# A change to a kernel

A Trainium2 kernel in Tile. Each change is traced through the code before it is run; then its result is given, and at the end why.

## The inputs

From the reference program:

~~~python
D_MODEL = 1024
BATCH = 1
SEQ = 256
DEPTH = 1
DEC_BATCH = 1
DEC_SEQ = 2048
PAST_LEN = 128
GRID_W = 64
WIN_ROWS = 8
WIN_COLS = 16
NA_HEADS = 8
NA_HEAD_DIM = D_MODEL // 16
NA_WIDTH = NA_HEADS * NA_HEAD_DIM
F_GROUPS = 8
F_GROUP_DIM = D_MODEL // 16
F_WIDTH = F_GROUPS * F_GROUP_DIM
MIX_WIDTH = NA_WIDTH + F_WIDTH
IN_WIDTH = 4 * NA_WIDTH + 2 * F_WIDTH
Q_BLOCK_COLS = 16
N_COL_BLOCKS = GRID_W // Q_BLOCK_COLS
K_SLAB_COLS = 2 * Q_BLOCK_COLS
RMS_EPS = 1e-6
NEG_INF = -1e30
kernel_name = 'hybrid_na_fourier_encoder'
_drawn_inputs = setup_inputs
def setup_inputs(seed: int = 0) -> dict:
    key = jax.random.key(seed)
    ks = jax.random.split(key, 12)
    f32 = jnp.float32
    nrm = lambda k, shp: jax.random.normal(k, shp, f32)
    return {
        'x_prompt': nrm(ks[0], (BATCH, SEQ, D_MODEL)),
        'x_sample': nrm(ks[1], (DEC_BATCH, DEC_SEQ, D_MODEL)),
        'w_in': nrm(ks[2], (DEPTH, D_MODEL, IN_WIDTH)) * D_MODEL ** -0.5,
        'rpb': nrm(ks[3], (DEPTH, NA_HEADS, 2 * WIN_ROWS - 1, 2 * WIN_COLS - 1)) * 0.5,
        'w_fourier': nrm(ks[4], (DEPTH, F_WIDTH, F_WIDTH)) * F_WIDTH ** -0.5,
        'b_fourier': nrm(ks[5], (DEPTH, F_WIDTH)) * 0.01,
        'g_pre': 1.0 + 0.1 * nrm(ks[6], (DEPTH, D_MODEL)),
        'g_na': 1.0 + 0.1 * nrm(ks[7], (DEPTH, NA_WIDTH)),
        'g_f': 1.0 + 0.1 * nrm(ks[8], (DEPTH, F_WIDTH)),
        'w_out': nrm(ks[9], (DEPTH, MIX_WIDTH, D_MODEL)) * MIX_WIDTH ** -0.5,
        'g_post': 1.0 + 0.1 * nrm(ks[10], (DEPTH, D_MODEL)),
    }
def setup_inputs(seed=0):
    import zlib
    import numpy as np
    out = dict(_drawn_inputs(seed))
    spreads = {}
    factors = {'b_fourier': 7.811}
    for name, (base, spread) in spreads.items():
        noise = np.random.default_rng([zlib.crc32(name.encode()), seed]).standard_normal(out[name].shape)
        drawn = base * np.exp(spread * noise) if base else spread * noise
        out[name] = __import__('jax').numpy.asarray(drawn.astype(out[name].dtype))
    for name, factor in factors.items():
        out[name] = (out[name] * factor).astype(out[name].dtype)
    return out
~~~

## The kernel

This version passes the check below. Parts that the changes do not touch are left out, as marked.

~~~python
from collections import deque
from contextlib import ExitStack
import numpy as np
import concourse.bacc as bacc
import concourse.bass as bass
import concourse.tile as tile
from concourse import mybir
from concourse.bass_utils import run_bass_kernel_spmd
F32 = mybir.dt.float32
F32R = mybir.dt.float32r
AF = mybir.ActivationFunctionType
ALU = mybir.AluOpType
PSUM = bass.MemoryType.PSUM
DRAM = bass.MemoryType.DRAM
TP, TS = 256, 2048
T = TP + TS
D = 1024
KC = 8
NA = 512
EPS = 1e-6
# ... lines 21 to 26 stand in the diff
YS = 0
FN = 4
YB = 3
# ... lines 30 to 36 stand in the diff
WB = 2
EB = 3
MEND = 59
SQ = 288
MJ = 0
SJ = 1
LASTN = 3
TD = 6
MAN = {mybir.EngineType.Activation, mybir.EngineType.DVE, mybir.EngineType.Pool, mybir.EngineType.SP}
def constants():
    c = {}
    c["ident"] = np.eye(128, dtype=np.float32)
    n1 = np.arange(128)
    f1 = np.zeros((128, 128))
# ... lines 51 to 57 stand in the diff
    for g in range(16):
        for kl in range(4):
            k1 = 4 * g + kl
            for k2 in range(16):
                if k1:
                    k = k1 + 128 * k2
                elif k2 < 8:
                    k = 128 * k2
                else:
                    k = 64 + 128 * (k2 - 8)
                co = np.cos(2 * np.pi * ((n2 * k) % 2048) / 2048) * nrm
                si = np.sin(2 * np.pi * ((n2 * k) % 2048) / 2048) * nrm
                ca = k2 * 4 + kl
                cb = 64 + ca
                r0 = (kl * 2) * 16 + n2
                r1 = (kl * 2 + 1) * 16 + n2
                if k1:
                    d[r0, g, ca] = co
                    d[r1, g, ca] = -si
# ... lines 77 to 84 left out
    dn[:16, 0] = ((-1.0) ** n2) * nrm
    c["dnyq"] = dn
# ... lines 87 to 89 left out
    f256 = np.concatenate([np.cos(ang), np.sin(ang)], axis=1) / np.sqrt(256 * 64)
    c["f256"] = f256.reshape(4, 2, 32, 258).transpose(0, 2, 1, 3).reshape(128, 2, 258)
    f = np.arange(64)
    sl = np.arange(32)
    cs = np.zeros((128, 2, 64))
    c32 = np.zeros((128, 4, 96))
    for b in range(2):
        rows, cols = slice(64 * b, 64 * b + 64), slice(32 * b, 32 * b + 32)
        ang = 2 * np.pi * ((f[:, None] * sl[None, :]) % 64) / 64
        cs[rows, 0, cols] = np.cos(ang)
        cs[rows, 1, cols] = np.where(sl == 0, 0.0, np.sin(ang))
        for x in range(4):
            for r in range(3):
                c32[rows, x, 32 * r + 4 * (2 * x + b)] = (-1.0) ** f
    c["cs"] = cs
    c["c32"] = c32
    cm = np.zeros((128, 2, 40))
    for p in range(128):
        cc = 31 - p % 32
        for b in range(2):
            qc = 32 * b + cc
            ws = min(max(qc - 8, 0), 48)
            kc = 24 * b + np.arange(40)
            cm[p, b] = np.where((kc >= ws) & (kc < ws + 16), 0.0, BIG)
    c["cmask"] = cm.reshape(128, 80)
    rm = np.zeros((128, 11))
    for p in range(128):
        rr = p // 32
        i = np.arange(11)
        rm[p] = np.where((i - rr >= 0) & (i - rr < 8), 0.0, BIG)
    c["rmask"] = rm
    return {k: np.ascontiguousarray(v.astype(np.float32)) for k, v in c.items()}
def layout(inp):
# ... lines 123 to 129 stand in the diff
    a["wz"] = np.stack([m[:, :, h * 128:(h + 1) * 128].transpose(1, 0, 2) for m in (zf, za, k, q) for h in range(4)])
    rpb = inp["rpb"][0]
    rp = np.zeros((4, 8, 12, 79), rpb.dtype)
    for rr in range(4):
        rp[rr, :, :, 24:55] = rpb[:, 3 - rr:15 - rr, :]
    cols = np.arange(32)[:, None] + np.arange(40)[None, :]
    tt = np.stack([rp[:, :, :, cols + s] for s in (8, 0)])
    a["tt"] = tt.reshape(2, 4, 4, 2, 12, 32, 40).transpose(2, 1, 5, 0, 3, 4, 6).reshape(4, 128, 2, 2, 480)
    a["wf"] = inp["w_fourier"][0].reshape(4, 128, 512).transpose(1, 0, 2)
    a["bf"] = inp["b_fourier"][0].reshape(4, 128).T
    a["gpre"] = inp["g_pre"][0].reshape(KC, 128).T
    a["gmix"] = np.concatenate([inp["g_na"][0], inp["g_f"][0]]).reshape(8, 128).T
    a["wo"] = inp["w_out"][0].reshape(2, 4, 128, D)
    a["gpost"] = inp["g_post"][0].reshape(1, D)
    return {k: np.ascontiguousarray(v) for k, v in a.items()}
def pbc(ap, n=128):
    return bass.AP(tensor=ap.tensor, offset=ap.offset, ap=[[0, n]] + [list(d) for d in ap.ap[1:]])
def newton(nc, y, s, t):
    if y.shape[-1] == 1:
        nc.vector.scalar_tensor_tensor(out=t, in0=y, scalar=s, in1=y, op0=ALU.mult, op1=ALU.mult)
    else:
# ... lines 151 to 165 stand in the diff
    nc.tensor.matmul(out, ll, rh, start=False, stop=last)
def build(tc, A, O):
    nc = tc.nc
    es = ExitStack()
    es.enter_context(tc.manual_schedule(engines={mybir.EngineType.PE}))
    cst = es.enter_context(tc.tile_pool(name="cst", bufs=1))
    dr = es.enter_context(tc.tile_pool(name="dr", bufs=1, space=DRAM))
    qD = dr.tile([4, 128, T], F32, name="qD")
    kD = dr.tile([4, 128, T], F32, name="kD")
    vD = dr.tile([2, 36, 32, 512], F32, name="vD")
# ... lines 176 to 183 stand in the diff
    ident = cst.tile([128, 128], F32, name="ident")
    ones = cst.tile([128, 1], F32, name="ones")
    nc.vector.memset(ones, 1.0)
# ... lines 187 to 197 stand in the diff
    cm = cst.tile([128, 2, 40], F32, name="cm")
    rmask = cst.tile([128, 11], F32, name="rmask")
    pf = ExitStack()
    gp = es.enter_context(tc.tile_pool(name="gp", bufs=NG))
    ph = ExitStack()
    hp = ph.enter_context(tc.tile_pool(name="hp", bufs=1))
    st = ph.enter_context(tc.tile_pool(name="st", bufs=2))
    ps = es.enter_context(tc.tile_pool(name="ps", bufs=3, space=PSUM))
    mmc = [0]
    def mmt(n):
# ... lines 208 to 350 stand in the diff
        mm3(nc, pz, f1h, f1l, uh, ul, True, True)
# ... lines 352 to 363 stand in the diff
            o = st.tile([128, 512], F32, tag="f", name="uo", bufs=3)
# ... lines 365 to 444 stand in the diff
        r = []
        for j in range(2):
            z = gt([128, 2, 512], F32, "zg")
            for i in range(2):
                g8 = (gq * 4 + 2 * j + i) * 8
                nc.sync.dma_start(z[:, i, :], ZD[g8:g8 + 8].rearrange("o n c -> (o n) c"))
            r += [z[:, 0, :], z[:, 1, :]]
        return r
    def load_d(j):
        return load([128, 8, 128], A["d2"][:, 8 * j:8 * j + 8, :], "d2")
    zgs = [load_z(0)]
    d2 = [load_d(0)]
    zgs.append(load_z(1))
    d2.append(load_d(1))
    ph.close()
    kp = es.enter_context(tc.tile_pool(name="kp", bufs=2, side="right"))
    tp = es.enter_context(tc.tile_pool(name="tp", bufs=1, side="right"))
    jl = es.enter_context(tc.tile_pool(name="jl", bufs=3, side="right"))
    pq_ = ExitStack()
    sqp = pq_.enter_context(tc.tile_pool(name="sqp", bufs=1, side="right"))
    sqs = sqp.tile([128, T], F32, name="sqs")
    ab = pf.enter_context(tc.tile_pool(name="ab", bufs=1))
    ptb = [ps.tile([128, 512], F32, tag="t", name="ptb", bufs=2) for i in range(2)]
    for x in ptb:
        nc.vector.memset(x, 0.0)
    pg = ExitStack()
    sm = pg.enter_context(tc.tile_pool(name="smF", bufs=1))
    f256 = sm.tile([128, 2, 258], F32, name="f256")
    nc.sync.dma_start(f256, A["f256"])
# ... lines 474 to 476 left out
    nc.sync.dma_start(cs2, A["cs"])
    c32 = sm.tile([128, 4, 96], F32, name="c32")
    nc.sync.dma_start(c32, A["c32"])
    wf = sm.tile([128, 4, 512], F32, name="wf")
    nc.sync.dma_start(wf, A["wf"])
    AB = []
    for m in range(2):
        AB.append([ab.tile([128, 2, NCOL], F32R, name=f"ab{x}{m}") for x in "hl"])
    a32 = ab.tile([96, NCOL], F32R, name="a32")
    AC = [[x[:, c % 2] for x in AB[c // 2]] for c in range(4)]
    def split_ps(dh, dl, src):
        nc.scalar.copy(dh, src)
        nc.vector.tensor_tensor(out=dl, in0=src, in1=dh.bitcast(F32), op=ALU.subtract)
    def dft(p, c, pairs):
        sts = [(p[32 * r:32 * r + 32], slice(256, 512, 8)) for r in range(3)] if c == 4 else \
            [(p, slice(c * 128, c * 128 + 128))]
        for out, cols in sts:
            for x, (z, d) in enumerate(pairs):
                nc.tensor.matmul(out, z[:, cols], d, start=x == 0, stop=x == len(pairs) - 1)
    def split_ab(c, view, p):
        if c < 4:
            split_ps(view(AC[c][0]), view(AC[c][1]), p)
        else:
            nc.scalar.copy(view(a32), p)
            lo = view(a32[64:96])
            nc.vector.tensor_tensor(out=lo, in0=p[64:96], in1=lo.bitcast(F32), op=ALU.subtract)
    def stage2(gq, zg, c):
# ... lines 504 to 506 left out
        p = ps.tile([np_, 4, 64], F32, tag="c" if x else "b", name="pab", bufs=1 if x else 2)
# ... lines 508 to 511 left out
        if gq == 0:
            p = ps.tile([np_, 1], F32, tag="a", name="pny")
            dft(p, c, [(zg[0], dnyq[:, m:m + 1])])
            split_ab(c, lambda a: a[:, 1024:1025], p)
        if gq == 2:
            p = ps.tile([np_, 129], F32, tag="a", name="pup")
# ... lines 518 to 521 left out
    def pq(m):
        h = gt([128, 2, 512], F32R, "pqh")
        l = gt([128, 2, 512], F32R, "pql")
        for c in range(2):
            p = ps.tile([128, 512], F32, tag="a", name="ppq")
# ... lines 527 to 529 left out
        PQ.append((h, l))
    def pq32():
        p = ps.tile([96, 512], F32, tag="a", name="ppq")
        for c in range(4):
            nc.tensor.matmul(p, c32[:, c], wf[:, c], start=c == 0, stop=c == 3)
        nc.scalar.copy(w32, p)
        nc.vector.tensor_tensor(out=w32[32:64], in0=p[32:64], in1=w32[32:64].bitcast(F32), op=ALU.subtract)
    for gq in range(4):
        for c in range(5):
            stage2(gq, zgs[gq], c)
        if gq < 2:
            zgs.append(load_z(gq + 2))
# ... lines 542 to 545 left out
    pg.close()
    KQ = T // 4
    def load_k(pr):
        kh = kp.tile([128, T], F32R, tag="kh", name="kh")
        kl = kp.tile([128, T], F32R, tag="kl", name="kl")
        return kh, kl
    def fetch_k(kk, pr, x):
        ts = slice(x * (T // 2), (x + 1) * (T // 2))
        nc.sync.dma_start(kk[1][:, ts].bitcast(F32), kD[pr, :, ts])
    def split_k(kk, x):
        ts = slice(x * KQ, (x + 1) * KQ)
        nc.scalar.copy(kk[0][:, ts], kk[1][:, ts].bitcast(F32))
        nc.gpsimd.tensor_tensor(out=kk[1][:, ts], in0=kk[1][:, ts].bitcast(F32), in1=kk[0][:, ts].bitcast(F32),
                                op=ALU.subtract)
    def load_t(pr):
        tt = tp.tile([128, 2, 2, 480], F32, tag="tt", name="tt")
        return tt, [(tt, A["tt"][pr])]
    def mask_t(tt, b, h):
        v = tt[:, b, h].rearrange("p (i x) -> p i x", x=40)
        nc.gpsimd.tensor_tensor(out=v, in0=cm[:, b].unsqueeze(1).to_broadcast([128, 12, 40]), in1=v,
                                op=ALU.subtract)
    def mask_i(ti, tt, b, h):
        nc.gpsimd.tensor_tensor(out=ti[:, b, h].rearrange("p (i x) -> p i x", x=40),
                                in0=tt[:, b, h, :440].rearrange("p (i x) -> p i x", x=40),
                                in1=rmask.unsqueeze(2).to_broadcast([128, 11, 40]), op=ALU.add)
    vmain = {}
    def get_v(pr, key):
        if (pr, key) not in vmain:
            t = jl.tile([128, 2, 128], F32, tag="vm", name="vm", bufs=6)
            blk = key % 9
            nc.sync.dma_start(t, vD[:, 4 * blk:4 * blk + 4, :, pr * 128:pr * 128 + 128]
                              .rearrange("b r c e -> (r c) b e"))
            vmain[pr, key] = t
        return vmain[pr, key]
    def units_of(pr):
        units = []
        for rb in ORDER:
            if rb == 0:
                g = dict(k0=0, nr=4, t0=4, blks=[0])
            elif rb == 1:
                g = dict(k0=4, nr=8, t0=4, blks=[1, 2])
            elif rb == 8:
                g = dict(k0=28, nr=8, t0=0, blks=[7 + 9, 8 + 9])
            else:
                g = dict(k0=4 * rb - 4, nr=11, t0=0, blks=[rb - 1, rb, rb + 1])
            g["rb"] = rb
            g["pr"] = pr
            for b in range(2):
                units.append((g, b))
        return units
    def prep(g):
        rb, pr = g["rb"], g["pr"]
        cs = slice(pr * 128, pr * 128 + 128)
        ts = slice(rb * 256, rb * 256 + 256)
        qh = jl.tile([128, 256], F32R, tag="qh", name="qh", bufs=3)
        ql = jl.tile([128, 256], F32R, tag="ql", name="ql", bufs=3)
        nc.sync.dma_start(ql.bitcast(F32), qD[pr, :, ts])
        g["qh"], g["ql"] = qh, ql
        g["v"] = [get_v(pr, x) for x in g["blks"]]
        ve = jl.tile([88, 2, 128], F32, tag="ve", name="ve", bufs=3)
        for b in range(2):
            c0 = 0 if b == 0 else 24
            nc.sync.dma_start(ve[:8 * g["nr"], b, :], vD[1 - b, g["k0"]:g["k0"] + g["nr"], c0:c0 + 8, cs])
        g["ve"] = ve
        za = jl.tile([128, 256], F32, tag="za", name="za", bufs=3)
        nc.sync.dma_start(za, zD[1, cs, ts])
        g["za"] = za
    def split_q(g):
        qh, ql = g["qh"], g["ql"]
        nc.scalar.copy(qh, ql.bitcast(F32))
        nc.gpsimd.tensor_tensor(out=ql, in0=ql.bitcast(F32), in1=qh.bitcast(F32), op=ALU.subtract)
    U = [units_of(pr) for pr in range(4)]
# ... lines 618 to 632 left out
    wo1 = [[gt([128, 2, 512], F32R, "wo1") for c in range(4)] for n in range(2)]
    for n in range(2):
        for c in range(4):
            nc.sync.dma_start(wo1[n][c].bitcast(F32),
                              woD[1, :, c, :, n * 512:n * 512 + 512].rearrange("x p d -> p x d"))
    prep(U[0][4][0])
    split_q(U[0][0][0])
    pg = ExitStack()
    sm = pg.enter_context(tc.tile_pool(name="smY", bufs=2))
    sqy = pq_.enter_context(tc.tile_pool(name="sqy", bufs=1, side="right"))
    y0 = sqy.tile([128, 2, 4, 128], F32, name="y0")
    fn = []
    for e in range(4):
        Y = sqy.tile([128, T], F32, tag="Y", name="Y", bufs=2)
        for ti in (2, 0, 1):
            n = 386 if ti == 2 else 384
            cs = slice(384 * ti, 384 * ti + n)
            p1 = ps.tile([128, 512], F32, tag="a", name="py1")
            p2 = ps.tile([128, 512], F32, tag="b", name="py2", bufs=2)
            es_ = slice(e * 128, e * 128 + 128)
            for m, p in ((0, p1), (1, p2)):
                if m == 0:
                    nc.tensor.matmul(p[:, :n], w32[:, es_], a32[:, cs], start=True, stop=False)
                for c in range(2):
                    mm3(nc, p[:, :n], PQ[m][0][:, c, es_], PQ[m][1][:, c, es_],
                        AB[m][0][:, c, cs], AB[m][1][:, c, cs], m == 1 and c == 0, c == 1)
            t1 = sm.tile([128, 386], F32, tag="t1", name="t1", bufs=3)
            nc.scalar.activation(t1[:, :n], p1[:, :n], AF.Identity, bias=bfs[:, e:e + 1])
            def comb(out, sl, op, view=None):
                a, b = t1[:, sl], p2[:, sl]
                if view is not None:
                    a, b = view(a), view(b)
                nc.vector.tensor_tensor(out=out, in0=a, in1=b, op=op)
# ... lines 666 to 669 left out
            Y3 = Y[:, TP:].rearrange("p (k l) -> p k l", l=128)
            comb(Y3[:, k20:k20 + nk, l0:64], slice(0, nk * 64), ALU.subtract, lambda a: v3(a)[:, :, l0:64])
            kend = 15 - k20 - nk
            comb(Y3[:, 15 - k20:kend if kend >= 0 else None:-1, 127:64:-1], slice(0, nk * 64), ALU.add,
                 lambda a: v3(a)[:, :, 1:64])
            Yt = Y[:, TP:].rearrange("p (k l) -> p k l", l=64)
            col = lambda a: a.rearrange("p (k l) -> p k l", l=64)[:, :, 0:1]
            if ti == 0:
                comb(Yt[:, 30:20:-2, 0:1], slice(64, 384), ALU.add, col)
            elif ti == 1:
                comb(Yt[:, 12:16:2, 0:1], slice(0, 128), ALU.subtract, col)
                comb(Yt[:, 20:16:-2, 0:1], slice(0, 128), ALU.add, col)
                comb(Yt[:, 1:9:2, 0:1], slice(128, 384), ALU.subtract, col)
                comb(Yt[:, 31:23:-2, 0:1], slice(128, 384), ALU.add, col)
            else:
                comb(Yt[:, 9:17:2, 0:1], slice(0, 256), ALU.subtract, col)
                comb(Yt[:, 23:15:-2, 0:1], slice(0, 256), ALU.add, col)
                comb(Y[:, TP + 1024:TP + 1025], slice(256, 257), ALU.subtract)
                comb(Y[:, 0:129], slice(257, 386), ALU.subtract)
                comb(Y[:, 255:128:-1], slice(258, 385), ALU.add)
                nc.sync.dma_start(yD[1, e, :, :TP], Y[:, :TP])
            if e == 3 and ti == 2:
                sq = sm.tile([128, SQ], F32, tag="sqf", name="sqf", bufs=2)
                nc.scalar.activation(sq[:, :TP], Y[:, :TP], AF.Square)
                nc.vector.tensor_tensor(out=sqs[:, :TP], in0=sqs[:, :TP], in1=sq[:, :TP], op=ALU.add)
                nc.gpsimd.tensor_tensor(out=y0[:, 0, 3], in0=Y[:, :128], in1=y0[:, 1, 3], op=ALU.mult)
            if e == 2 and ti == 2:
                nc.sync.dma_start(y0[:, 0, :3], yD[1, :3, :, :128].rearrange("c p t -> p c t"))
                nc.sync.dma_start(y0[:, 1], zD[0, :, :128].rearrange("(c p) t -> p c t", p=128))
# ... lines 699 to 707 left out
        for i in range(T // SQ):
            ts = slice(i * SQ, i * SQ + SQ)
            if e == 0:
                nc.scalar.activation(sqs[:, ts], Y[:, ts], AF.Square)
            elif e < 3:
                sq = sm.tile([128, SQ], F32, tag="sqf", name="sqf", bufs=2)
# ... lines 714 to 719 left out
    order.enter_context(tc.manual_schedule(engines=MAN))
    pt = ExitStack()
    jp = pt.enter_context(tc.tile_pool(name="jp", bufs=2))
    sm = pt.enter_context(tc.tile_pool(name="smA", bufs=2))
# ... lines 724 to 727 left out
    def f_norm(j):
        if j == 0:
            fn.append(ps.tile([128, 18], F32, tag="a", name="pfn", bufs=3))
# ... lines 731 to 734 left out
    tiles = [{"t": t, "half": 1} for t in range(18)]
# ... lines 736 to 740 left out
    def ys_load(d):
        t, half = d["t"], d["half"]
        ts = slice(t * 128, t * 128 + 128)
# ... lines 744 to 747 left out
        d["raw"] = sm.tile([128, 4, 128], F32, tag="yr", name="yr")
# ... lines 749 to 754 left out
            nc.gpsimd.tensor_tensor(out=d["raw"], in0=d["raw"], in1=d["z"], op=ALU.mult)
# ... lines 756 to 761 left out
        nc.vector.tensor_tensor(out=l[:, :n], in0=d["raw"][:, :n], in1=h[:, :n].bitcast(F32), op=ALU.subtract)
        if "last" in d:
            ys_last(d)
    def ys_last(d):
        h, l, src = d["h"], d["l"], d["last"]
# ... lines 767 to 797 left out
    def a_evac(d, n, p):
# ... lines 799 to 802 left out
        of, xt, sa = d["of"], d["xt"], d["sa"]
# ... lines 804 to 817 left out
    def last_piece(d):
        t = d["t"]
        tr = slice(t * 128, t * 128 + 128)
        of, xt, sa = d["of"], d["xt"], d["sa"]
# ... lines 822 to 843 left out
        nc.scalar.activation(y, l, AF.Exp, scale=-0.5)
# ... lines 845 to 850 left out
    def a_out(d, x):
        t = d["t"]
        tr = slice(t * 128, t * 128 + 128)
        of, xt, sa = d["of"], d["xt"], d["sa"]
# ... lines 855 to 863 left out
    man = [False]
# ... lines 865 to 899 left out
    def fill(k):
        while k > 0:
            if not cur:
# ... lines 903 to 923 left out
                cur.append([d, n, 0, ps.tile([128, 512], F32, tag="a" if x else "b", name="po", bufs=3 if x else 2)])
            d, n, j, p = cur[0]
            half, t = d["half"], d["t"]
# ... lines 927 to 957 left out
    def scores(u):
# ... lines 959 to 961 left out
        kk = [k.rearrange("p (r c) -> p r c", c=64) for k in KK[u["pr"]]]
# ... lines 963 to 972 left out
        for h in range(2):
# ... lines 974 to 977 left out
            nc.scalar.activation(w[:, h, :n], w[:, h, :n], AF.Exp, bias=m[:, h:h + 1], scale=-1.0,
                                 accum_out=m[:, 2 + h:3 + h])
# ... lines 980 to 1015 left out
    def pv(u):
        g, b, pr = u["g"], u["b"], u["pr"]
# ... lines 1018 to 1026 left out
        ts = slice(rb * 256, rb * 256 + 256)
# ... lines 1028 to 1035 left out
        else:
            sq = jp.tile([128, 4, 32], F32, tag="sqa", name="sqa", bufs=2)
# ... lines 1038 to 1050 left out
    NU = len(UU) // 4
    WO = []
    KK = {0: knext}
    TT, TI = {0: ttn}, {0: tin}
    sq3 = sqy.tile([128, T], F32, tag="Y", name="sq3", bufs=2)
    for s in range(len(UU) + LAG + 2):
        pr, i = divmod(s, NU)
# ... lines 1058 to 1096 left out
        if pr == 0 and FN - 4 <= i < FN - 1:
            ts = slice(TP + (i + 4 - FN) * 683, min(TP + (i + 5 - FN) * 683, T))
            nc.scalar.activation(sq3[:, ts], Y[:, ts], AF.Square)
        if pr == 0 and FN - 3 <= i < FN:
            ts = slice(TP + (i + 3 - FN) * 683, min(TP + (i + 4 - FN) * 683, T))
# ... lines 1102 to 1122 left out
        if 0 < pr < 4 and i in (1, 2, 3, 4):
            if i == 1:
                TI[pr] = tp.tile([128, 2, 2, 440], F32, tag="ti", name="ti")
# ... lines 1126 to 1130 left out
    order.enter_context(tc.manual_schedule(engines=MAN))
    man[0] = True
# ... lines 1133 to 1138 left out
def kernel(**inputs):
    arrays = {**layout({k: np.asarray(v) for k, v in inputs.items()}), **constants()}
    nc = bacc.Bacc("TRN2", target_bir_lowering=False, num_devices=1, dynamic_dma_scratch_size=1024)
    A = {k: nc.dram_tensor(k, v.shape, mybir.dt.from_np(v.dtype), kind="ExternalInput").ap()
# ... lines 1143 to 1149 left out
~~~

## The check

Each version is built for the chip and then run in the instruction-level simulator with its race detector on. The run must end, and the outputs must be finite and agree with the reference within bounds. A version can fail by a data race, a semaphore race, a deadlock, NaN or inf, wrong values, a read of memory that it has not written, or a refusal by the build. The simulator fills memory that was never written with NaN and refuses most reads of bytes that still belong to an earlier tile. Tile gives a tile its slot at its first write; tiles of one tag take their slots in the order in which the code first writes them, while other ready work may be reordered; a deadlock over slots is found when the kernel is built.

## Change 1, to the kernel above

~~~diff
--- before.py
+++ after.py
@@ -21,6 +21,7 @@
 BIG = 1e30
 NCOL = 1154
 NG = 13
+NK = 21
 ORDER = [0, 1, 8, 2, 3, 4, 5, 6, 7]
 LAG = 2
 FS = 2
@@ -30,7 +31,7 @@
 FR = 8
 FR0 = 7
 AS = 8
-XP = range(3, 14, 2)
+XP = range(5, 16, 2)
 AR = 24
 WS0 = 1
 PB = 2
@@ -51,7 +52,7 @@
     for k1 in range(64):
         f1[:, 2 * k1] = np.cos(2 * np.pi * ((k1 * n1) % 128) / 128)
         f1[:, 2 * k1 + 1] = np.sin(2 * np.pi * ((k1 * n1) % 128) / 128) if k1 else (-1.0) ** n1
-    c["f1"] = f1.reshape(8, 4, 2, 2, 128).transpose(0, 2, 1, 3, 4).reshape(128, 128)
+    c["f1"] = f1.reshape(8, 4, 2, 2, 128).transpose(2, 0, 1, 3, 4).reshape(128, 128)
     nrm = 1.0 / np.sqrt(2048 * 64)
     n2 = np.arange(16)
     d = np.zeros((128, 16, 128))
@@ -123,7 +124,9 @@
     a = {}
     x = np.concatenate([inp["x_prompt"].reshape(TP, D), inp["x_sample"].reshape(TS, D)], 0)
     a["xn"] = x
-    a["xt"] = x.reshape(9, 4, 2, 32, KC, 128).transpose(0, 2, 5, 4, 1, 3).reshape(18, 128, KC, 128)
+    a["xt"] = x[:TP].reshape(4, 2, 32, KC, 128).transpose(1, 4, 3, 0, 2).reshape(2, 128, KC, 128)
+    a["xs"] = x[TP:].reshape(8, 4, 2, 2, 16, KC, 128).transpose(4, 6, 5, 2, 0, 1, 3).reshape(16, 128, KC, 128)
+    a["xq"] = x.reshape(3, 3, 4, 2, 32, 2, 4, 128).transpose(0, 5, 3, 7, 6, 1, 2, 4).reshape(3, 2, 2, 128, 4, 384)
     w = inp["w_in"][0].reshape(KC, 128, 6, 512)
     q, k, v, za, u, zf = [w[:, :, i] for i in range(6)]
     a["wv"], a["wu"] = [m.reshape(4, 2, 128, 512).transpose(0, 2, 1, 3) for m in (v, u)]
@@ -151,15 +154,6 @@
         nc.vector.tensor_tensor(out=t, in0=y, in1=y, op=ALU.mult)
         nc.vector.tensor_tensor(out=t, in0=t, in1=s, op=ALU.mult)
     nc.vector.tensor_scalar(t, t, -0.5, 1.5, ALU.mult, ALU.add)
-def rsqrt_act(nc, pool, dst, ssum, n, scale):
-    s = pool.tile([128, n], F32, tag="rs", name="rs")
-    nc.vector.tensor_scalar(s, ssum, scale, EPS, ALU.mult, ALU.add)
-    y = pool.tile([128, n], F32, tag="ry", name="ry")
-    nc.scalar.activation(y, s, AF.Sqrt)
-    nc.vector.reciprocal(y, y)
-    t = pool.tile([128, n], F32, tag="rt", name="rt")
-    newton(nc, y, s, t)
-    nc.vector.tensor_tensor(out=dst, in0=y, in1=t, op=ALU.mult)
 def mm3(nc, out, lh, ll, rh, rl, first, last):
     nc.tensor.matmul(out, lh, rh, start=first, stop=False)
     nc.tensor.matmul(out, lh, rl, start=False, stop=False)
@@ -176,8 +170,6 @@
     zD = dr.tile([2, 512, T], F32, name="zD")
     ZD = dr.tile([128, 16, 512], F32, name="ZD")
     uD = dr.tile([TP, 512], F32, name="uD")
-    invD = dr.tile([1, T], F32, name="invD")
-    sD = dr.tile([1, T], F32, name="sD")
     oD = dr.tile([T, D], F32, name="oD")
     yD = dr.tile([2, 4, 128, T], F32, name="yD")
     woD = dr.tile([2, 2, 4, 128, D], F32, name="woD")
@@ -187,11 +179,9 @@
     epst = cst.tile([128, 1], F32, name="epst")
     nc.vector.memset(epst, EPS)
     gpre = cst.tile([128, KC], F32, name="gpre")
-    gpq = cst.tile([128, KC], F32, name="gpq")
     gmix = cst.tile([128, KC], F32, name="gmix")
     bfs = cst.tile([128, 4], F32, name="bfs")
     invt = cst.tile([128, 18], F32, name="invt")
-    invu = cst.tile([128, 16], F32, name="invu")
     invf = cst.tile([128, 18], F32, name="invf")
     inva = cst.tile([128, 18], F32, name="inva")
     dnyq = cst.tile([128, 2], F32, name="dnyq")
@@ -208,143 +198,89 @@
         x = mmc[0] % 5 > 2
         mmc[0] += 1
         return ps.tile([128, n], F32, tag="t" if x else "a", name="mm", bufs=2 if x else 3)
-    hH = hp.tile([128, KC, T], F32R, name="hH")
-    hL = hp.tile([128, KC, T], F32R, name="hL")
-    raw = hp.tile([128, 2, 2, 512], F32, tag="ib", name="raw")
+    inv_all = hp.tile([128, T], F32, name="inv_all")
+    onesq = hp.tile([128, 128], F32, name="onesq")
+    nc.gpsimd.memset(onesq, 1.0)
     def gt(shape, dtype, name):
         return gp.tile(shape, dtype, tag="g", name=name)
     def load(shape, src, name):
         t = gt(shape, F32, name)
         nc.sync.dma_start(t, src)
         return t
-    def split(raw, shape, g, eng):
-        eng.tensor_tensor(out=raw, in0=raw, in1=g.unsqueeze(2).to_broadcast(shape), op=ALU.mult)
-        wh = gt(shape, F32R, "wh")
-        nc.scalar.copy(wh, raw)
-        wl = gt(shape, F32R, "wl")
-        nc.vector.tensor_tensor(out=wl, in0=raw, in1=wh.bitcast(F32), op=ALU.subtract)
-        return wh, wl
     US = [128, 2, 512]
-    def load_w(name, kp):
-        nc.sync.dma_start(raw[:, kp % 2], A[name][kp])
-    def w_tiles():
-        return gt(US, F32R, "wh"), gt(US, F32R, "wl")
-    def fold_u(kp):
+    BS = [128, KC, 128]
+    W = {"v": [], "u": []}
+    wt = []
+    wn = [0]
+    def chunk():
+        if wn[0] % 3 == 0:
+            wt.append(hp.tile([128, 3, 512], F32R, tag="k6", name="wc", bufs=NK))
+        wn[0] += 1
+        return wt[-1][:, (wn[0] - 1) % 3]
+    def split_w(m, src, ks=range(2)):
+        for k in ks:
+            h, l = chunk(), chunk()
+            g = gpre[:, len(W[m]):len(W[m]) + 1]
+            nc.scalar.activation(h, src[:, k], AF.Copy, scale=g)
+            nc.vector.scalar_tensor_tensor(out=l, in0=src[:, k], scalar=g, in1=h.bitcast(F32),
+                                           op0=ALU.mult, op1=ALU.subtract)
+            W[m].append((h, l))
+    def fold_u(raw):
         t = gt(US, F32, "uc")
-        gj = raw[:, kp % 2].rearrange("p k (g j) -> p k g j", j=64)
+        gj = raw.rearrange("p k (g j) -> p k g j", j=64)
         hgs = t.rearrange("p k (h g s) -> p k h g s", h=2, s=32)
         for k in range(2):
             nc.scalar.copy(hgs[:, k, :, :, 0], gj[:, k, :, ::32].rearrange("p g h -> p h g"))
         for h, op in ((0, ALU.add), (1, ALU.subtract)):
             nc.gpsimd.tensor_tensor(out=hgs[:, :, h, :, 1:], in0=gj[:, :, :, 1:32], in1=gj[:, :, :, 63:32:-1], op=op)
         return t
-    def split_w(w, kp, ks=range(2), src=None):
-        wh, wl = w
-        for k in ks:
-            g = gpre[:, 2 * kp + k:2 * kp + k + 1]
-            r = (raw[:, kp % 2] if src is None else src)[:, k]
-            nc.scalar.activation(wh[:, k], r, AF.Copy, scale=g)
-            nc.vector.scalar_tensor_tensor(out=wl[:, k], in0=r, scalar=g, in1=wh[:, k].bitcast(F32),
-                                           op0=ALU.mult, op1=ALU.subtract)
     def xload(c):
-        return load([128, KC, 128], A["xt"][c], "xr")
-    man = ExitStack()
-    man.enter_context(tc.manual_schedule(engines=MAN))
-    warm = cst.tile([128, 1], F32, name="warm")
-    nc.scalar.activation(warm, ones, AF.Sqrt)
-    nc.sync.dma_start(raw[:, 0, 0], A["wv"][0][:, 0])
-    nc.sync.dma_start(gpre, A["gpre"])
-    xs = [gt([128, KC, 128], F32, "xr")]
-    nc.sync.dma_start(xs[0][:, :4], A["xt"][0][:, :4])
-    nc.sync.dma_start(raw[:, 0, 1], A["wv"][0][:, 1])
-    nc.sync.dma_start(xs[0][:, 4:], A["xt"][0][:, 4:])
-    load_w("wv", 1)
-    xs.append(xload(1))
-    wv = [w_tiles() for j in range(4)]
+        xs[c] = load(BS, A["xt"][c] if c < 2 else A["xs"][c - 2], "xr")
     def x_split(c, ks=slice(0, 8)):
-        xr = xs[c][:, ks]
-        ts = slice(c * 128, c * 128 + 128)
-        h, l = hH[:, ks, ts], hL[:, ks, ts]
-        nc.scalar.copy(h, xr)
-        (nc.gpsimd if c in XP else nc.vector).tensor_tensor(out=l, in0=xr, in1=h.bitcast(F32), op=ALU.subtract)
+        if c not in xh:
+            xh[c] = gt(BS, F32R, "xh"), gt(BS, F32R, "xl")
+        h, l = xh[c][0][:, ks], xh[c][1][:, ks]
+        nc.scalar.copy(h, xs[c][:, ks])
+        (nc.gpsimd if c in XP else nc.vector).tensor_tensor(out=l, in0=xs[c][:, ks], in1=h.bitcast(F32),
+                                                            op=ALU.subtract)
     def x_square(c):
-        xr = xs[c]
+        xr = xs.pop(c)
         nc.scalar.activation(xr, xr, AF.Square)
-        sq = st.tile([128, 128], F32, tag="sq", name="sq", bufs=4)
-        nc.vector.tensor_reduce(out=sq, in_=xr.rearrange("p k t -> p t k"), axis=mybir.AxisListType.X, op=ALU.add)
-        return sq
-    def v_mm(c, kps):
-        if c not in vps:
-            vps[c] = ps.tile([128, 512], F32, tag="b", name="pv", bufs=2) if c % 7 > 4 else mmt(512)
-        ts = slice(c * 128, c * 128 + 128)
-        for kp in kps:
-            for k in range(2):
-                kk = 2 * kp + k
-                mm3(nc, vps[c], hH[:, kk, ts], hL[:, kk, ts], wv[kp][0][:, k], wv[kp][1][:, k],
-                    kk == 0, kk == KC - 1)
+        if c % 2 == 0:
+            sqs_[c] = st.tile([128, 256], F32, tag="sq", name="sq")
+        nc.vector.tensor_reduce(out=sqs_[c - c % 2][:, c % 2 * 128:c % 2 * 128 + 128],
+                                in_=xr.rearrange("p k t -> p t k"), axis=mybir.AxisListType.X, op=ALU.add)
+    def stats(c):
+        p = ps.tile([128, 256], F32, tag="c", name="pst", bufs=1)
+        nc.tensor.matmul(p, onesq, sqs_.pop(c), start=True, stop=True)
+        s, y, t = [st.tile([128, 256], F32, tag="r" + x, name="r" + x, bufs=1) for x in "syt"]
+        nc.vector.tensor_scalar(s, p, 1.0 / D, EPS, ALU.mult, ALU.add)
+        nc.scalar.activation(y, s, AF.Sqrt)
+        nc.vector.reciprocal(y, y)
+        newton(nc, y, s, t)
+        nc.vector.tensor_tensor(out=y, in0=y, in1=t, op=ALU.mult)
+        for x in range(2):
+            yx = y[:, 128 * x:128 * x + 128]
+            nc.vector.tensor_tensor_reduce(out=t[:, 128 * x:128 * x + 128], in0=yx, in1=ident, scale=1.0, scalar=0.0,
+                                           op0=ALU.mult, op1=ALU.add, accum_out=invt[:, c + x:c + x + 1])
+            if c:
+                nc.scalar.copy(inv_all[:, TP:].rearrange("p (a b x n) -> p n b a x", b=2, x=8, n=16)[:, c + x - 2],
+                               yx.rearrange("p (b a x) -> p b a x", b=2, x=8))
+        if c == 0:
+            nc.scalar.copy(inv_all[:, :TP], y)
+    def p_mm(m, c, kps):
+        if (m, c) not in acc:
+            acc[m, c] = mmt(512)
+        xh_, xl_ = xh[c]
+        for kk in range(2 * kps[0], 2 * kps[-1] + 2):
+            mm3(nc, acc[m, c], xh_[:, kk], xl_[:, kk], W[m][kk][0], W[m][kk][1], kk == 0, kk == KC - 1)
     def v_out(c):
         o = st.tile([128, 512], F32, tag="f", name="vo", bufs=3)
-        nc.scalar.activation(o, vps.pop(c), AF.Copy, scale=invt[:, c:c + 1])
-        nc.sync.dma_start(vD[c % 2, c // 2 * 4:c // 2 * 4 + 4].rearrange("r c e -> (r c) e"), o)
-    def stats(c):
-        p = ps.tile([128, 2], F32, tag="c", name="pst", bufs=1)
-        for j in range(2):
-            nc.tensor.matmul(p[:, j:j + 1], sqs_.pop(c + j), ones, start=True, stop=True)
-        rsqrt_act(nc, st, invt[:, c:c + 2], p, 2, 1.0 / D)
-    f1 = st.tile([128, 128], F32, name="f1", bufs=1)
-    f1h = st.tile([128, 128], F32R, name="f1h", bufs=1)
-    f1l = st.tile([128, 128], F32R, name="f1l", bufs=1)
-    sqs_, vps = {}, {}
-    uw, uc = [], []
-    split_w(wv[0], 0, (0,))
-    x_split(0, slice(0, 4))
-    split_w(wv[0], 0, (1,))
-    x_split(0, slice(4, 8))
-    load_w("wv", 2)
-    xs.append(xload(2))
-    split_w(wv[1], 1)
-    x_split(1)
-    load_w("wv", 3)
-    xs.append(xload(3))
-    split_w(wv[2], 2)
-    x_split(2)
-    split_w(wv[3], 3)
-    for c, kps in ((0, (0, 1)), (1, (0, 1)), (0, (2,)), (1, (2,)), (2, (0, 1, 2)), (0, (3,)), (1, (3,)), (2, (3,))):
-        v_mm(c, kps)
-    sqs_[0] = x_square(0)
-    for c in range(18):
-        if c + 3 < 18:
-            x_split(c + 3)
-        if c + 1 < 18:
-            sqs_[c + 1] = x_square(c + 1)
-        if c + 4 < 18:
-            xs.append(xload(c + 4))
-        if c > 2:
-            v_mm(c, range(4))
-        if c % 2 == 1:
-            stats(c - 1)
-        if c % 2 == 0 and c > 1:
-            v_out(c - 2)
-            v_out(c - 1)
-        if c == 5:
-            for t, n in ((ident, "ident"), (gmix, "gmix"), (bfs, "bf"), (dnyq, "dnyq"), (rmask, "rmask"), (f1, "f1")):
-                nc.sync.dma_start(t, A[n])
-            nc.sync.dma_start(cm, A["cmask"].rearrange("p (b x) -> p b x", b=2))
-        if c == 7:
-            nc.vector.tensor_scalar(gpq, gpre, -0.125, None, ALU.mult)
-            nc.scalar.copy(f1h, f1)
-            nc.vector.tensor_tensor(out=f1l, in0=f1, in1=f1h.bitcast(F32), op=ALU.subtract)
-        if c in (11, 12):
-            load_w("wu", c - 11)
-        if c in (14, 16):
-            uc.append(fold_u(c // 2 - 7))
-            load_w("wu", c // 2 - 5)
-        if c in (15, 17):
-            uw.append(w_tiles())
-            split_w(uw[-1], c // 2 - 7, src=uc[-1])
-    v_out(16)
-    v_out(17)
-    man.close()
+        nc.scalar.activation(o, acc.pop(("v", c)), AF.Copy, scale=invt[:, c:c + 1])
+        if c < 2:
+            nc.sync.dma_start(vD[c, :4].rearrange("r c e -> (r c) e"), o)
+        else:
+            nc.sync.dma_start(vD[:, 4:].rearrange("b r (h n) e -> n b (r h) e", n=16)[c - 2], o)
     pend = []
     def u_stage1(n2, uh, ul):
         pz = ps.tile([128, 512], F32, tag="b", name="pz", bufs=2)
@@ -352,12 +288,8 @@
         z = st.tile([128, 512], F32, tag="f", name="z", bufs=3)
         nc.vector.tensor_copy(z, pz)
         nc.sync.dma_start(ZD[:, n2, :], z)
-    def u_mm(g, p, ks):
-        cols = slice(g * 128, g * 128 + 128) if g < 2 else slice(TP + g - 2, T, 16)
-        for k in ks:
-            wh, wl = uw[k // 2]
-            mm3(nc, p, hH[:, k, cols], hL[:, k, cols], wh[:, k % 2, :], wl[:, k % 2, :], k == 0, k == KC - 1)
-    def u_out(g, p):
+    def u_out(g):
+        p = acc.pop(("u", g))
         if pend:
             u_stage1(*pend.pop())
         if g < 2:
@@ -365,80 +297,276 @@
             nc.scalar.activation(o, p, AF.Copy, scale=invt[:, g:g + 1])
             nc.sync.dma_start(uD[g * 128:g * 128 + 128, :], o)
             return
-        n2 = g - 2
-        uh = st.tile([128, 512], F32R, tag="fh", name="uh", bufs=2)
-        nc.scalar.activation(uh, p, AF.Copy, scale=invu[:, n2:n2 + 1])
-        ul = st.tile([128, 512], F32R, tag="ul", name="ul", bufs=1)
-        nc.vector.scalar_tensor_tensor(out=ul, in0=p, scalar=invu[:, n2:n2 + 1], in1=uh.bitcast(F32),
+        uh = st.tile([128, 512], F32R, tag="e", name="uh", bufs=6)
+        nc.scalar.activation(uh, p, AF.Copy, scale=invt[:, g:g + 1])
+        ul = st.tile([128, 512], F32R, tag="e", name="ul", bufs=6)
+        nc.vector.scalar_tensor_tensor(out=ul, in0=p, scalar=invt[:, g:g + 1], in1=uh.bitcast(F32),
                                        op0=ALU.mult, op1=ALU.subtract)
-        pend.append((n2, uh, ul))
-    BS = [128, KC, 128]
-    uw += [w_tiles() for x in range(2)]
-    for gs in (range(4), *((g,) for g in range(4, 14)), range(14, 18)):
-        ps_ = [mmt(512) for g in gs]
-        for g, p in zip(gs, ps_):
-            u_mm(g, p, range(4))
-        if gs[0] == 0:
-            p18 = ps.tile([18, 128], F32, tag="c", name="p18", bufs=1)
-            nc.tensor.transpose(p18, invt, ident)
-            t18 = st.tile([18, 128], F32, name="t18", bufs=1)
-            nc.vector.tensor_copy(t18, p18)
-            nc.sync.dma_start(invD.rearrange("o (t p) -> (o t) p", p=128), t18)
-            nc.sync.dma_start(invu, invD[0:1, TP:].rearrange("o (p n) -> p (o n)", n=16))
-            for x in (2, 3):
-                split_w(uw[x], x, src=fold_u(x))
-            inv_bc = hp.tile([128, T], F32, tag="ib", name="inv_bc")
-            nc.sync.dma_start(inv_bc, pbc(invD[0:1, :]))
-        if gs[0] == 14:
-            nraw = load(BS, A["wz"][0], "wr")
-            nw = split(nraw, BS, gpre, nc.gpsimd)
-        for g, p in zip(gs, ps_):
-            u_mm(g, p, range(4, 8))
-            u_out(g, p)
-    CH = [slice(0, 256)] + [slice(TP + 512 * i, TP + 512 * i + 512) for i in range(4)]
-    for b in range(16):
-        kind, blk = divmod(b, 4)
-        wh, wl = nw
-        if b < 15:
-            nw = split(load(BS, A["wz"][b + 1], "wr"), BS, gpq if b + 1 >= 12 else gpre, nc.gpsimd)
-        hf, c = divmod(b // 2, 4)
-        if b % 2 == 0:
-            wraw = load([128, D], A["wo"][hf, c], "wr")
+        pend.append((g - 2, uh, ul))
+    NX = ((0, 0), (0, 1), (1, 0), (1, 1))
+    bop = {}
+    nx = {}
+    def n_load(sg):
+        for kh, b in NX:
+            nx[kh, b] = hp.tile([128, 4, 384], F32, tag="k6", name="nx", bufs=NK)
+            nc.sync.dma_start(nx[kh, b], A["xq"][sg, kh, b])
+    def n_scale(sg, kh, b, k):
+        v = nx[kh, b][:, k].rearrange("p (a j) -> p a j", a=3)
+        iv = inv_all[:, 768 * sg:768 * sg + 768].rearrange("p (a b j) -> p b a j", a=3, b=2)[:, b]
+        g = gpre[:, 4 * kh + k:4 * kh + k + 1]
+        nc.vector.scalar_tensor_tensor(out=v, in0=v, scalar=g, in1=iv, op0=ALU.mult, op1=ALU.mult)
+    def n_diff(x):
+        T2 = lambda o, i, j, op: nc.gpsimd.tensor_tensor(out=o, in0=i, in1=j, op=op)
+        if x == 0:
+            nx["t3"] = hp.tile([128, 4, 384], F32, tag="k6", name="nt", bufs=NK)
+            T2(nx["t3"], nx[1, 1], nx[0, 1], ALU.subtract)
+            T2(nx[0, 1], nx[0, 1], nx[0, 0], ALU.subtract)
+        elif x == 1:
+            T2(nx[0, 0], nx["t3"], nx[0, 0], ALU.add)
         else:
-            g = gmix[:, hf * 4 + c:hf * 4 + c + 1]
-            oh = gt([128, D], F32R, "wh")
-            nc.scalar.activation(oh, wraw, AF.Copy, scale=g)
-            ol = gt([128, D], F32R, "wl")
-            nc.vector.scalar_tensor_tensor(out=ol, in0=wraw, scalar=g, in1=oh.bitcast(F32), op0=ALU.mult,
-                                           op1=ALU.subtract)
-            nc.sync.dma_start(woD[hf, 0, c], oh.bitcast(F32))
-            nc.sync.dma_start(woD[hf, 1, c], ol.bitcast(F32))
-        rows = slice(blk * 128, blk * 128 + 128)
-        for cs in CH:
-            n = cs.stop - cs.start
-            p = mmt(512)
-            for k in range(KC):
-                mm3(nc, p[:, :n], wh[:, k, :], wl[:, k, :], hH[:, k, cs], hL[:, k, cs], k == 0, k == KC - 1)
-            if pend:
+            T2(nx[1, 0], nx[0, 0], nx[1, 0], ALU.subtract)
+    BSRC = ((0, 0), (1, 0), (0, 0), "t3", (0, 1), (1, 1), (1, 0))
+    def b_split(j):
+        h, l = [hp.tile([128, 4, 384], F32R, tag="k6", name="x" + x, bufs=NK) for x in "hl"]
+        src = nx[BSRC[j]]
+        nc.scalar.copy(h, src)
+        nc.vector.tensor_tensor(out=l, in0=src, in1=h.bitcast(F32), op=ALU.subtract)
+        bnew[j] = h, l
+        if j in (0, 1):
+            n_diff(j + 1)
+    ASRC = ((0, 0), (0, 1), 1, 2, 0, 3, (1, 1))
+    def w_load(i):
+        wr[i] = [load(BS, A["wz"][2 * (i % 8) + x], "wr") for x in range(2)]
+    def w_sums(i):
+        h = lambda f, k: wr[i][f][:, 4 * k:4 * k + 4]
+        o = [gt([128, 2, 4, 128], F32R, "ws") for x in range(4)]
+        r = [x[:, 1].bitcast(F32) for x in o]
+        T2 = lambda o, i, j, op: nc.gpsimd.tensor_tensor(out=o, in0=i, in1=j, op=op)
+        T2(r[0], h(1, 0), h(1, 1), ALU.add)
+        T2(r[1], r[0], h(0, 0), ALU.subtract)
+        T2(r[2], h(0, 0), h(1, 0), ALU.subtract)
+        T2(r[3], h(0, 1), r[1], ALU.subtract)
+        wo[i] = o
+    def a_split(i, j):
+        x = ASRC[j]
+        if type(x) is tuple:
+            o = gt([128, 2, 4, 128], F32R, "wa")
+            src = wr[i][x[0]][:, 4 * x[1]:4 * x[1] + 4]
+        else:
+            o = wo[i][x]
+            src = o[:, 1].bitcast(F32)
+        if i % 8 < 6:
+            nc.scalar.copy(o[:, 0], src)
+            nc.vector.tensor_tensor(out=o[:, 1], in0=src, in1=o[:, 0].bitcast(F32), op=ALU.subtract)
+        else:
+            nc.scalar.activation(o[:, 0], src, AF.Copy, scale=-0.125)
+            nc.vector.scalar_tensor_tensor(out=o[:, 1], in0=src, scalar=-0.125, in1=o[:, 0].bitcast(F32),
+                                           op0=ALU.mult, op1=ALU.subtract)
+        aop[i, j] = o
+    bnew, aop, wr, wo = {}, {}, {}, {}
+    man = ExitStack()
+    man.enter_context(tc.manual_schedule(engines=MAN))
+    warm = cst.tile([128, 1], F32, name="warm")
+    nc.scalar.activation(warm, ones, AF.Sqrt)
+    f1 = st.tile([128, 128], F32, name="f1", bufs=1)
+    f1h = st.tile([128, 128], F32R, name="f1h", bufs=1)
+    f1l = st.tile([128, 128], F32R, name="f1l", bufs=1)
+    sqs_, acc, xs, xh = {}, {}, {}, {}
+    raw = {0: gt(US, F32, "wr")}
+    nc.sync.dma_start(raw[0][:, 0], A["wv"][0][:, 0])
+    nc.sync.dma_start(gpre, A["gpre"])
+    xs[0] = gt(BS, F32, "xr")
+    nc.sync.dma_start(xs[0][:, :4], A["xt"][0][:, :4])
+    nc.sync.dma_start(raw[0][:, 1], A["wv"][0][:, 1])
+    nc.sync.dma_start(xs[0][:, 4:], A["xt"][0][:, 4:])
+    raw[1] = load(US, A["wv"][1], "wr")
+    xload(1)
+    split_w("v", raw[0][:, 0:1], (0,))
+    x_split(0, slice(0, 4))
+    split_w("v", raw[0][:, 1:2], (0,))
+    x_split(0, slice(4, 8))
+    raw[2] = load(US, A["wv"][2], "wr")
+    xload(2)
+    split_w("v", raw[1])
+    x_split(1)
+    raw[3] = load(US, A["wv"][3], "wr")
+    xload(3)
+    split_w("v", raw[2])
+    x_split(2)
+    nc.sync.dma_start(ident, A["ident"])
+    for x in range(2):
+        raw[4 + x] = load(US, A["wu"][x], "wr")
+    split_w("v", raw[3])
+    x_split(3)
+    for c, kps in ((0, (0, 1)), (1, (0, 1)), (0, (2,)), (1, (2,)), (2, (0, 1, 2)), (0, (3,)), (1, (3,)), (2, (3,)),
+                   (3, range(4))):
+        p_mm("v", c, kps)
+    for c in range(2):
+        x_square(c)
+    raw[6] = load(US, A["wu"][2], "wr")
+    nc.sync.dma_start(f1, A["f1"])
+    split_w("u", fold_u(raw[4]))
+    raw[7] = load(US, A["wu"][3], "wr")
+    stats(0)
+    split_w("u", fold_u(raw[5]))
+    for c in range(2):
+        v_out(c)
+    for c in range(2, 4):
+        x_square(c)
+    xload(4)
+    split_w("u", fold_u(raw[6]))
+    stats(2)
+    split_w("u", fold_u(raw[7]))
+    for c in range(2, 4):
+        v_out(c)
+    nc.scalar.copy(f1h, f1)
+    nc.vector.tensor_tensor(out=f1l, in0=f1, in1=f1h.bitcast(F32), op=ALU.subtract)
+    x_split(4)
+    x_square(4)
+    for c in range(5, 8):
+        xload(c)
+    for kps in (0, 1), (2,), (3,):
+        for c in range(4):
+            p_mm("u", c, kps)
+    x_split(5)
+    x_square(5)
+    for c in range(4):
+        u_out(c)
+    for c in range(4, 18):
+        if c < 15:
+            x_split(c + 2)
+            x_square(c + 2)
+        if c == 14:
+            x_split(17)
+            x_square(17)
+        if c + 4 < 18:
+            xload(c + 4)
+        p_mm("v", c, range(4))
+        if c % 2 == 0 and c < 14:
+            stats(c)
+        if c in (14, 15):
+            if c == 14:
+                stats(14)
+            else:
+                stats(16)
+        v_out(c)
+        if c == 5:
+            for t, n in ((gmix, "gmix"), (bfs, "bf"), (dnyq, "dnyq"), (rmask, "rmask")):
+                nc.sync.dma_start(t, A[n])
+            nc.sync.dma_start(cm, A["cmask"].rearrange("p (b x) -> p b x", b=2))
+        if c == 12:
+            n_load(0)
+        if c == 13:
+            w_load(0)
+        if c == 15:
+            w_sums(0)
+            w_load(1)
+        if c in (15, 16):
+            for kh, b in NX[2 * (c - 15):2 * (c - 15) + 2]:
+                for k in range(4):
+                    n_scale(0, kh, b, k)
+        if c == 16:
+            n_diff(0)
+            for j in range(3):
+                a_split(0, j)
+            b_split(0)
+        if c == 17:
+            for j in range(3, 7):
+                a_split(0, j)
+            b_split(1)
+        p_mm("u", c, range(4))
+        u_out(c)
+    for j in range(2, 7):
+        b_split(j)
+    man.close()
+    for i in range(24):
+        sg, pr = divmod(i, 8)
+        kind, blk = divmod(2 * pr, 4)
+        if pr == 0:
+            bop = dict(bnew)
+        o = [st.tile([128, 768], F32, tag="f", name="f", bufs=3) for x in range(2)]
+        uu = {}
+        def e_(name):
+            uu[name] = st.tile([128, 384], F32, tag="e", name=name, bufs=6)
+            return uu[name]
+        def dst(f, b):
+            if kind % 2 == 0:
+                return o[f].rearrange("p (x b c) -> p b x c", b=2, c=32)[:, b]
+            if kind == 1:
+                return o[f].rearrange("p (a b j) -> p b a j", b=2, j=128)[:, b]
+            return o[f].rearrange("p (a b r c) -> p b a r c", b=2, r=4, c=32)[:, b, :, :, ::-1]
+        def src(a):
+            if kind % 2 == 0:
+                return a.rearrange("p (x c) -> p x c", c=32)
+            if kind == 1:
+                return a.rearrange("p (a j) -> p a j", j=128)
+            return a.rearrange("p (a r c) -> p a r c", r=4, c=32)
+        def comb(f, b, u, p, op=ALU.add):
+            nc.vector.tensor_tensor(out=dst(f, b), in0=src(uu[u]), in1=src(p), op=op)
+        def store(f):
+            if kind < 2:
+                global_silu[0] = nc.scalar.activation(o[f], o[f], AF.Silu)
+                nc.sync.dma_start(zD[kind, (blk + f) * 128:(blk + f) * 128 + 128, 768 * sg:768 * sg + 768], o[f])
+            else:
+                nc.sync.dma_start((kD if kind == 2 else qD)[blk + f, :, 768 * sg:768 * sg + 768], o[f])
+        global_silu = [None]
+        for j in range(7):
+            if i < 23:
+                if j == 0:
+                    w_sums(i + 1)
+                a_split(i + 1, j)
+            if j == 3 and i < 22:
+                w_load(i + 2)
+            if sg < 2:
+                if pr == 3 and j == 4:
+                    n_load(sg + 1)
+                x = 7 * (pr - 4) + j
+                if 0 <= x < 16:
+                    n_scale(sg + 1, *NX[x // 4], x % 4)
+                if x == 16:
+                    n_diff(0)
+                if x == 19:
+                    b_split(0)
+                if pr == 7 and j:
+                    b_split(j)
+            if j == 5 and i < 16:
+                hf, c = divmod(i // 2, 4)
+                if i % 2 == 0:
+                    wraw = load([128, D], A["wo"][hf, c], "wr")
+                else:
+                    g = gmix[:, hf * 4 + c:hf * 4 + c + 1]
+                    oh = gt([128, D], F32R, "wh")
+                    nc.scalar.activation(oh, wraw, AF.Copy, scale=g)
+                    ol = gt([128, D], F32R, "wl")
+                    nc.vector.scalar_tensor_tensor(out=ol, in0=wraw, scalar=g, in1=oh.bitcast(F32), op0=ALU.mult,
+                                                   op1=ALU.subtract)
+                    nc.sync.dma_start(woD[hf, 0, c], oh.bitcast(F32))
+                    nc.sync.dma_start(woD[hf, 1, c], ol.bitcast(F32))
+            p = mmt(512)[:, :384]
+            at = aop.pop((i, j))
+            bh, bl = bop[j]
+            for k in range(4):
+                mm3(nc, p, at[:, 0, k], at[:, 1, k], bh[:, k], bl[:, k], k == 0, k == 3)
+            if j == 1 and pend:
                 u_stage1(*pend.pop())
-            f = st.tile([128, 512], F32, tag="f", name="f", bufs=3)
-            if kind == 1:
-                nc.vector.tensor_tensor(out=f[:, :n], in0=p[:, :n], in1=inv_bc[:, cs], op=ALU.mult)
-            elif kind == 3:
-                c3 = lambda a: a.rearrange("p (x c) -> p x c", c=32)
-                nc.vector.tensor_tensor(out=c3(f[:, :n])[:, :, ::-1], in0=c3(p[:, :n]), in1=c3(inv_bc[:, cs]),
-                                        op=ALU.mult)
+            if j == 0:
+                nc.scalar.copy(e_("s1"), p)
+            elif j == 1:
+                comb(0, 0, "s1", p)
+            elif j < 4:
+                u = uu["s1" if j == 2 else "u2"]
+                nc.vector.tensor_tensor(out=e_("u%d" % j), in0=u, in1=p, op=ALU.add)
+            elif j == 4:
+                nc.vector.tensor_tensor(out=e_("u4"), in0=uu["u2"], in1=p, op=ALU.add)
+                comb(1, 1, "u3", p)
+            elif j == 5:
+                comb(0, 1, "u4", p)
+                store(0)
             else:
-                for i in range(2):
-                    half = lambda a: a.rearrange("p (a b r c) -> p a b r c", b=2, r=4, c=32)[:, :, i]
-                    nc.vector.tensor_tensor(
-                        out=f[:, :n].rearrange("p (a r b c) -> p a r b c", r=4, b=2, c=32)[:, :, :, i],
-                        in0=half(p[:, :n]), in1=half(inv_bc[:, cs]), op=ALU.mult)
-            if kind < 2:
-                silu = nc.scalar.activation(f[:, :n], f[:, :n], AF.Silu)
-                nc.sync.dma_start(zD[kind, rows, cs], f[:, :n])
-            else:
-                nc.sync.dma_start((kD if kind == 2 else qD)[blk, :, cs], f[:, :n])
+                comb(1, 0, "u3", p, ALU.subtract)
+                store(1)
+        if kind < 2:
+            silu = global_silu[0]
     with tc.issue_after(silu.ins):
         nc.scalar.preload_act_table_set("natural_log_exp_and_others")
     def load_z(gq):
~~~

### Trace

1. Inventory of the diff, in order.
   - Constants: new `NK = 21`; `XP` becomes 5, 7, ..., 15; `NG = 13` is unchanged context.
   - Host: the `f1` row order changes; `xt` covers the prompt only; `xs` and `xq` are new.
   - Removed: `rsqrt_act`, `invD`, `sD`, `gpq`, `invu`, `hH`, `hL` and the `raw` tile.
   - hp: `inv_all` [128, 2304], `onesq`, and tag `k6` with 21 slots (weight chunks, `nx`, `nt`, `xh`/`xl`).
   - gp tag `g`, 13 slots of 4096 bytes: now also holds `xh[c]` and `xl[c]`, beside x tiles, raw weights and fold results.
   - `stats`: a [128,256] PSUM tile in tag `c`, then `invt` and `inv_all`.
   - Startup and the 18-tile loop are rewritten for v and u together; `u_out` uses tag `e`.
   - The projection becomes 24 steps of seven block products, with stores to `zD`, `kD`, `qD`.

2. Token layouts. `xq` splits a token as sg*768 + a*256 + r*64 + b*32 + c and puts columns in order (a, r, c) per b, which is 3*4*32 = 384. `n_scale` reads `inv_all` as (a b j) with j = r*32 + c. For tiles 0 and 1, `y` has order (b r c), the same. For `xs`, tile n has columns (b, a, r, h), and the copy targets `(a b x n)` with x = 2r + h, so j = 16x + n = r*32 + h*16 + n. The two agree.

3. Are the seven products a right block product? `w_sums` gives S1 = A21+A22, S2 = S1-A11, S3 = A11-A21, S4 = A12-S2. `n_diff` gives t3 = B22-B12, T1 = B12-B11, T2 = t3+B11 after `b_split(0)`, and T4 = T2-B21 after `b_split(1)`. The results are C11 = P(0)+P(1), u2 = P(0)+P(2), u3 = u2+P(3), C22 = u3+P(4), C12 = u2+P(4)+P(5), C21 = u3-P(6). The algebra holds. The q scale -0.125 applies at pr 6 and 7, which are kind 3.

4. `stats` readers. `onesq` sums the partitions into all 128 rows; the product with `ident` picks y[p,p] for `invt`. `ident` is loaded before `stats(0)`. At c = 4 `stats(4)` follows squares 4 and 5; at c = 15 `stats(16)` follows `x_square(17)` of c = 14, ahead of `v_out(16)`. No unwritten column is read.

5. Tag `k6`, 21 slots. Weights take 32 chunks, 11 tiles. `n_load(0)` gives 15, `nt` 16, `b_split(0)` 18, `b_split(1)` 20. The later splits are issued after the last weight reads at c = 17, so slots return. In steady state there are 14 `bop` tiles, then 4 `nx`, `nt` and two new split tiles, exactly 21. `b_split(j)` at pr 7 follows the last product on the old operand j-1, which frees two. That fits with none to spare.

6. Tag `g` gets the same count at startup. First writes in code order up to `x_split(3)` are:
   raw0, xs0, raw1, xs1, xh0, xl0, raw2, xs2, xh1, xl1, raw3, xs3, xh2, xl2, raw4, raw5, xh3, xl3.
   That is 18 tiles. The lines are `raw[4 + x] = load(US, A["wu"][x], "wr")` twice, then `split_w("v", raw[3])` and `x_split(3)`.

7. Which of the first 17 can be released before xl3 is first written? raw0 to raw3 are each last read by their `split_w`, all ahead of `x_split(3)`, so four return. Still held are xs0 to xs3 (4), xh/xl of 0, 1 and 2 (6), and raw4 and raw5 (2), which is 12. xh3 is the 13th, and xl3 needs a 14th slot.

8. Can a later instruction free one while xl3 waits? Each holder in turn:
   - xs0: its last accessor is the `tensor_reduce` in `x_square(0)`, on the Vector engine. xl3 is written by the Vector engine too, since 3 is not in `XP = range(5, 16, 2)`. This stretch is under `tc.manual_schedule(engines=MAN)`, which names DVE, and the reduce stands after the subtract of `x_split(3)`. The Square on ScalarE may run, but the reduce may not pass. xs1 and xs2 end with the same kind of reduce.
   - xs3: xl3's own source.
   - xh0/xl0 through xh2/xl2: last read by `p_mm("u", c, ...)`, which needs the u chunks. Those come from `split_w("u", fold_u(raw[4]))` and its successors, whose DVE half comes after xl3, and whose `uc` tile has tag `g` and is first written after xl3.
   - raw4, raw5: released only after `fold_u` reads them. Its first instruction writes `uc`, which needs a `g` slot behind xl3. Hence no release.
   - xh3: read by xl3's own subtract.
   Every release depends on xl3.

9. Could a miscount rescue it? The weight chunks are in hp tag `k6`, not `g`; `sq` is in st. `x_split(0)` is called twice but allocates once through `if c not in xh`. Both raw0 halves are one tile. The in-place Square keeps xs0 the same tile. Nothing lowers 14, and `NG` stays 13.

10. Space. k6 129024, inv_all 9216, onesq 512, g 53248; st: f 9216, e 12288, sq 2048, the three r tags 3072, f1 set 1536. The sum is 220160 bytes. The listed cst tiles add roughly 1.5 KB and the kernel asks for a scratch of 1024, against 229376 bytes active per the Trainium skill's page on SBUF. More than 5 KiB remains, so lack of space does not come first.

11. PSUM tags a 3, b 2, t 2, c 1 make eight banks. The four v accumulators take a, a, a, t, and the u ones follow after `v_out`. No fault shows there.

12. Weighing: algebra, layouts, PSUM and `k6` close. The `g` tag needs 14 live slots out of 13 at `x_split(3)`, on a fixed instruction order, so it is met on every schedule. The forecast is a slot deadlock around xl3, found at build.

Verdict before the run: it deadlocks (chance of passing: 5 in 100).

### Result

The version deadlocked.

~~~text
DeadlockException: Deadlock detected!
Tile xl_168 (needed by I-170, InstTensorTensor from kernel.py::244) is waiting for a slot of tag 'g' of pool 'gp' (bufs=13); all of that tag's slots are held by wr_157, wr_159, xh_121, xh_139, xh_152, xh_167, xl_122, xl_140, xl_153, xr_110, xr_116, xr_132, xr_145.
If the tiles on a line above must be live at the same time, raise bufs= for their tag or give some of them another tag.
  line 1273, in kernel: with tile.TileContext(nc) as tc:
~~~

## Why change 1 failed

Another version passed the same check. Against the failing version (the hunks that bear on the fault; 2 others are left out):

~~~diff
--- before.py
+++ after.py
@@ -394,14 +392,16 @@
     split_w("v", raw[2])
     x_split(2)
     nc.sync.dma_start(ident, A["ident"])
+    split_w("v", raw[3])
+    for c in range(2):
+        x_square(c)
     for x in range(2):
         raw[4 + x] = load(US, A["wu"][x], "wr")
-    split_w("v", raw[3])
     x_split(3)
     for c, kps in ((0, (0, 1)), (1, (0, 1)), (0, (2,)), (1, (2,)), (2, (0, 1, 2)), (0, (3,)), (1, (3,)), (2, (3,)),
                    (3, range(4))):
         p_mm("v", c, kps)
-    for c in range(2):
+    for c in range(2, 4):
         x_square(c)
     raw[6] = load(US, A["wu"][2], "wr")
     nc.sync.dma_start(f1, A["f1"])
@@ -411,8 +411,6 @@
     split_w("u", fold_u(raw[5]))
     for c in range(2):
         v_out(c)
-    for c in range(2, 4):
-        x_square(c)
     xload(4)
     split_w("u", fold_u(raw[6]))
     stats(2)
~~~

Tag `g` has `NG = 13` slots. Up to `x_split(3)`, 18 of its tiles are first written. Only `raw[0]` to `raw[3]` can be released, by their `split_w` calls, which leaves 14 wanted together. The message lists the 13 holders: four `xr` (`xs[0]` to `xs[3]`), four `xh`, three `xl`, and `wr_157` and `wr_159`, likely `raw[4]` and `raw[5]`. `xl_168` is the fourteenth.

No holder can leave first. The `xr` tiles end in the `tensor_reduce` of `x_square`, which `manual_schedule(engines=MAN)` keeps on DVE behind the subtract that writes `xl_168`. The `xh` and `xl` tiles wait for the u products, whose chunks come from later DVE work. The last `wr` tiles wait for `fold_u`, whose `uc` also needs a `g` slot behind `xl_168`.

The repair moves `x_square(0)` and `x_square(1)` ahead of the `wu` loads and `x_split(3)`, which returns two slots. At `xl_168` twelve tiles are live. It also moves `x_square(2)` and `x_square(3)` ahead of `raw[6]` and the folds. This cures the cycle, while `bufs` stays 13. The deciding rules include the slot at first write and first writes in code order, both from the stated check, beside the DVE order that `manual_schedule(engines=MAN)` in the code keeps; the count comes from the code and the message.

On a chip. The build stops while the instructions are being ordered, so no program exists and nothing reaches a chip.

The trace in hindsight. The forecast was right. Steps 6 to 8 decided it: 18 first writes, four releases, 12 holders before `xh3`, then `xl3` one too many; the message names that tile and those 13 holders. Step 10's 220160 bytes recounts correctly. It rests on the scratch of 1024 in the code where the Trainium skill's SBUF page reserves 16 KiB; the printed hunks of the passing version leave those pools alone, and it built and ran, which supports that step as well as the PSUM and `k6` counts of steps 5 and 11, though two hunks are not shown. The trace never followed tag `g` past startup: whether the four `ws` tiles per `w_sums` would have stalled later is not shown by this run.

To carry over. When a change puts new long-lived tiles under an existing tag on manually ordered engines, list that tag's first writes in code order and, at each, count the tiles whose last reader is ordered after it, against `bufs`.
